# A change to a kernel

A Trainium2 kernel in Tile. Each change is traced through the code before it is run; then its result is given, and at the end why.

## The inputs

From the reference program:

~~~python
D_MODEL = 1024
BATCH = 1
SEQ = 512
DEPTH = 1
POOL_GROUPS = 4
POOL_WINDOWS = (2, 4, 8, 16)
POOL_WIDTH = D_MODEL // 2
POOL_GROUP_DIM = POOL_WIDTH // POOL_GROUPS
N_HEADS = 8
QK_NOPE_DIM = 128
QK_ROPE_DIM = 64
V_DIM = 128
Q_LORA = D_MODEL // 4
KV_LORA = D_MODEL // 8
QK_DIM = QK_NOPE_DIM + QK_ROPE_DIM
ROPE_THETA = 10000.0
Q_BLOCK = 128
D_FF = 4 * D_MODEL
EPS = 1e-6
IN_COLS = POOL_WIDTH + Q_LORA + KV_LORA + QK_ROPE_DIM + 2 * D_MODEL
SPLITS = tuple(np.cumsum([POOL_WIDTH, Q_LORA, KV_LORA, QK_ROPE_DIM, D_MODEL]).tolist())
kernel_name = "hybrid_pool_mla_gated_block"
_drawn_inputs = setup_inputs
def setup_inputs(seed: int = 0) -> dict:
    key = jax.random.key(seed)
    ks = jax.random.split(key, 24)
    L, D = DEPTH, D_MODEL
    def w(k, shape, fan_in):
        return jax.random.normal(k, shape, jnp.float32) * fan_in ** -0.5
    def gain(k, shape):
        return 1.0 + 0.01 * jax.random.normal(k, shape, jnp.float32)
    x = jax.random.normal(ks[0], (BATCH, SEQ, D), jnp.float32)
    offsets = jax.random.randint(ks[1], (BATCH, 1), 0, 1024, jnp.int32)
    positions = (jnp.arange(SEQ, dtype=jnp.int32)[None, :] + offsets).astype(jnp.int32)
    return {
        "x": x,
        "positions": positions,
        "g_mix": gain(ks[2], (L, D)),
        "w_in": w(ks[3], (L, D, IN_COLS), D),
        "b_gate": 0.01 * jax.random.normal(ks[4], (L, 2 * D), jnp.float32),
        "pool_w": w(ks[5], (L, POOL_GROUPS, POOL_GROUP_DIM, POOL_GROUP_DIM), POOL_GROUP_DIM),
        "pool_scale": gain(ks[6], (L, POOL_WIDTH)),
        "w_pool_proj": w(ks[7], (L, POOL_WIDTH, D), POOL_WIDTH),
        "g_q": gain(ks[8], (L, Q_LORA)),
        "w_uq": w(ks[9], (L, Q_LORA, N_HEADS * QK_DIM), Q_LORA),
        "g_kv": gain(ks[10], (L, KV_LORA)),
        "w_ukv": w(ks[11], (L, KV_LORA, N_HEADS * (QK_NOPE_DIM + V_DIM)), KV_LORA),
        "w_attn_proj": w(ks[12], (L, N_HEADS * V_DIM, D), N_HEADS * V_DIM),
        "w_out": w(ks[13], (L, D, D), D),
        "g_mlp": gain(ks[14], (L, D)),
        "w_mlp_in": w(ks[15], (L, D, D_FF), D),
        "w_mlp_out": w(ks[16], (L, D_FF, D), D_FF),
        "g_final": gain(ks[17], (D,)),
    }
def setup_inputs(seed=0):
    import zlib
    import numpy as np
    out = dict(_drawn_inputs(seed))
    spreads = {}
    factors = {'g_mix': 8.0,
     'b_gate': 37.645,
     'pool_scale': 39.856,
     'g_q': 41.95,
     'g_kv': 44.45,
     'g_mlp': 40.453,
     'g_final': 32.812}
    for name, (base, spread) in spreads.items():
        noise = np.random.default_rng([zlib.crc32(name.encode()), seed]).standard_normal(out[name].shape)
        drawn = base * np.exp(spread * noise) if base else spread * noise
        out[name] = __import__('jax').numpy.asarray(drawn.astype(out[name].dtype))
    for name, factor in factors.items():
        out[name] = (out[name] * factor).astype(out[name].dtype)
    return out
~~~

## The kernel

This version passes the check below. Parts that the changes do not touch are left out, as marked.

~~~python
import math
from contextlib import ExitStack
import numpy as np
import concourse.bass as bass
import concourse.tile as tile
from concourse import mybir
from concourse._compat import with_exitstack
from concourse.masks import make_identity, make_causal_mask
F32 = mybir.dt.float32
F32R = mybir.dt.float32r
I32 = mybir.dt.int32
AF = mybir.ActivationFunctionType
# ... lines 13 to 15 left out
P = 128
S = 512
D = 1024
NT = S // P
KD = D // P
# ... lines 21 to 24 left out
QL = 256
KVL = 128
PW = 512
WINDOWS = (2, 4, 8, 16)
FF = 4096
EPS = 1e-6
SCALE = 1.0 / math.sqrt(DN + DR)
C_Q = PW
C_GA = PW + QL + KVL + DR
C_GB = C_GA + D
# ... lines 35 to 41 stand in the diff
                 w_out, g_mlp, w_mlp_in, w_mlp_out, g_final, inv_freq, inv_count, out):
    nc = tc.nc
    def pool(stack, name, bufs=1, space=None, side=None):
        kw = {} if space is None else {"space": space}
        if side is not None:
            kw["side"] = side
        return stack.enter_context(tc.tile_pool(name=name, bufs=bufs, reuse_waits="tile", **kw))
    def f32(ap):
        return ap.bitcast(F32)
    def split(src, hi, lo, lo_eng=None):
        nc.scalar.copy(hi, src)
        (lo_eng or nc.vector).tensor_tensor(out=lo, in0=src, in1=f32(hi), op=ALU.subtract)
    def mm3(acc, whi, wlo, ahi, alo, first, last):
        nc.tensor.matmul(acc, whi, ahi, start=first, stop=False)
        nc.tensor.matmul(acc, whi, alo, start=False, stop=False)
        nc.tensor.matmul(acc, wlo, ahi, start=False, stop=last)
    const = pool(ctx, "const")
    wp = pool(ctx, "wp")
    small = pool(ctx, "small", bufs=4)
    spill = ctx.enter_context(tc.tile_pool(name="spill", bufs=1, space=bass.MemoryType.DRAM))
    ident = const.tile([P, P], F32, name="ident")
    mask = const.tile([P, P], F32, name="mask")
    neghalf = const.tile([P, 2], F32, name="neghalf")
    vec = const.tile([P, 20], F32, name="vec")
    bg, psc = vec[:, :2 * KD], vec[:, 2 * KD:]
    def rstd_of(ms, n, tag):
        v = small.tile([P, n], F32, name=tag + "v", tag=tag + "v")
        nc.vector.tensor_scalar_add(v, ms, EPS)
        r = small.tile([P, n], F32, name=tag + "r", tag=tag + "r")
        nc.gpsimd.tensor_tensor(out=r, in0=v, in1=neghalf[:, :n], op=ALU.pow)
        return r
    nchunk = [0]
# ... lines 74 to 80 stand in the diff
            nc.sync.dma_start(view(raw), src)
        if parts:
            return raw, hi, lo
        split(raw[:, :cols], hi[:, :cols], lo[:, :cols])
        return hi, lo
    def chunk(src, a, b, own=None):
        v = lambda t: t[:, :a * b].rearrange("p (a b) -> p a b", a=a)
        hi, lo = load_chunk([(v, src)], a * b, own=own)
        return v(hi), v(lo)
    w_in_v = w_in.rearrange("(k p) c -> p k c", p=P)
    x_v = x.rearrange("(t p) d -> t p d", p=P)
    def proj_t(acc, w, a_hi, a_lo, k0, k1, kn):
        whi, wlo = w
        for k in range(k0, k1):
            mm3(acc, whi[:, k, :], wlo[:, k, :], a_hi[:, k, :], a_lo[:, k, :], k == 0, k == kn - 1)
    def norm_rows(xt, t, g_bc, tmp, tag):
        junk = tmp.tile([P, D], F32, name=f"{tag}junk{t}", tag="junk", bufs=1)
        ms = small.tile([P, 1], F32, name=f"{tag}ms{t}", tag=tag + "ms")
        nc.scalar.activation(junk, xt, AF.Square, scale=1.0 / math.sqrt(D), accum_out=ms)
        r = rstd_of(ms, 1, tag)
        h = tmp.tile([P, D], F32, name=f"{tag}h{t}", tag="hrow")
        for c in range(2):
            cs = slice(c * 512, (c + 1) * 512)
            nc.vector.scalar_tensor_tensor(out=h[:, cs], in0=xt[:, cs], scalar=r, in1=g_bc[:, cs],
                                           op0=ALU.mult, op1=ALU.mult)
        return h
    def transpose_rows(h, t, hi, lo, psT, tag):
        for half in range(2):
            pt = psT.tile([P, 4, P], F32, name=f"{tag}pt{t}_{half}", tag="T")
            for j in range(4):
                k = half * 4 + j
                nc.tensor.transpose(pt[:, j, :], h[:, k * P:(k + 1) * P], ident)
            dst = (slice(None), slice(half * 4, half * 4 + 4), slice(t * P, (t + 1) * P))
            split(pt, hi[dst], lo[dst])
# ... lines 115 to 127 left out
    qr = lat.tile([P, NT, NH * DR], F32, name="qr")
# ... lines 129 to 131 left out
    NG = FF // P // FFG
    HALF = FFG // 2
    QB = {"11": (0, 0), "12": (1, 0), "21": (0, 1), "22": (1, 1)}
    def block(q, name):
        kh, fh = QB[name]
        c = (q * FFG + fh * HALF) * P
        return w1_v[:, kh * 4:kh * 4 + 4, c:c + HALF * P]
    IN_DRAM = [(q, n) for q in range(NG) for n in ((1, 3, 2, 4) if q == 0 else (1, 3))]
    sums = {(q, n): spill.tile([P, 4, HALF * P], F32, name=f"S{n}_{q}") for q, n in IN_DRAM}
    def sum_copies():
        for q, n in IN_DRAM:
            nc.scalar.dma_start(sums[q, n], block(q, {1: "21", 3: "11", 2: "11", 4: "12"}[n]))
            yield
    def sum_adds():
        for q, n in IN_DRAM:
            src = block(q, "22") if n == 1 else block(q, "21") if n == 3 else sums[q, 1 if n == 2 else 2]
            nc.gpsimd.dma_start(sums[q, n], src, accum_op=ALU.add)
            yield
    copies, adds = sum_copies(), sum_adds()
    psT = pool(early, "psT", bufs=2, space=bass.MemoryType.PSUM)
    psM = pool(early, "psM", bufs=4, space=bass.MemoryType.PSUM)
    psS = pool(early, "psS", bufs=2, space=bass.MemoryType.PSUM)
    vs, qs, hs, vw, ww = {}, {}, {}, {}, {}
    def project_w(h):
        if h % 2 == 0:
# ... lines 157 to 160 left out
            split(vr.rearrange("p a b -> p (a b)"), vwh, vwl)
# ... lines 162 to 167 left out
        split(wr, wh, wl)
        ww[h] = wh, wl
    def project(h):
        if h % 2 == 0:
            vwh, vwl = vw.pop(h)
            v_hi = pj.tile([P, NT, 2 * DV], F32R, name=f"vhi{h}", tag="vhi")
            v_lo = pj.tile([P, NT, 2 * DV], F32R, name=f"vlo{h}", tag="vlo")
            for t2 in range(2):
                ps = psM.tile([P, 2, 2 * DV], F32, name=f"vps{h}_{t2}", tag="mm")
                for j in range(2):
                    tok = slice((2 * t2 + j) * P, (2 * t2 + j + 1) * P)
                    a = ps[:, j, :]
                    nc.tensor.matmul(a, ckv_hi[:, tok], vwh, start=True, stop=False)
                    nc.tensor.matmul(a, ckv_hi[:, tok], vwl, start=False, stop=False)
                    nc.tensor.matmul(a, ckv_lo[:, tok], vwh, start=False, stop=True)
                ts2 = slice(2 * t2, 2 * t2 + 2)
                split(ps, v_hi[:, ts2, :], v_lo[:, ts2, :])
            pt = psT.tile([P, S], F32, name=f"qrt{h}", tag="T")
            for t in range(NT):
                nc.tensor.transpose(pt[:, t * P:(t + 1) * P], qr[:, t, h * DR:(h + 2) * DR], ident)
            for j in range(2):
                q2 = pj.tile([P, S], F32R, name=f"qst{h + j}", tag=f"qst{j}")
                mine, other = slice(j * DR, (j + 1) * DR), slice((1 - j) * DR, (2 - j) * DR)
                nc.scalar.copy(q2[mine], pt[mine])
                nc.vector.tensor_tensor(out=q2[other], in0=pt[mine], in1=f32(q2[mine]), op=ALU.subtract)
                qs[h + j] = q2
                vs[h + j] = v_hi, v_lo
        wh, wl = ww.pop(h)
# ... lines 196 to 199 left out
        ps = psM.tile([P, S], F32, name=f"qps{h}", tag="mm")
        proj_t(ps, (wh, wl), cq_hi, cq_lo, 0, 2, 2)
        nc.scalar.mul(q_hi, ps, SCALE)
        nc.vector.scalar_tensor_tensor(out=q_lo, in0=ps, scalar=SCALE, in1=f32(q_hi),
                                       op0=ALU.mult, op1=ALU.subtract)
        ps = psM.tile([P, S], F32, name=f"kps{h}", tag="mm")
        mm3(ps, wh[:, 2, :], wl[:, 2, :], ckv_hi, ckv_lo, True, True)
        split(ps, k_hi, k_lo)
        hs[h] = q_hi, q_lo, k_hi, k_lo
    with ExitStack() as pre:
# ... lines 210 to 217 left out
        pos_i = tb.tile([P, NT], I32, name="pos_i")
        frq = tb.tile([P, 32], F32, name="frq")
        xs = [tmp.tile([P, D], F32, name=f"x{t}", tag="xt", bufs=4) for t in range(NT)]
        g_bc = tmp.tile([P, D], F32, name="g_bc", tag="g_bc", bufs=1)
# ... lines 222 to 230 left out
        lraw = [load_chunk([(lv, w_in_v[:, 2 * c:2 * c + 2, C_Q:C_Q + LAT])], 2 * LAT, True) for c in range(4)]
        lw = [(lv(hi), lv(lo)) for _, hi, lo in lraw]
# ... lines 233 to 246 left out
        ck, sk, cq, sq = (tb.tile([P, NT, 2, 32], F32, name=n) for n in ("ck", "sk", "cq", "sq"))
        def rotary_tables():
            pos_f = tb.tile([P, NT], F32, name="pos_f")
            nc.vector.tensor_copy(pos_f, pos_i)
            ang = tb.tile([P, NT, 32], F32, name="ang")
            for t in range(NT):
                nc.vector.tensor_scalar_mul(ang[:, t, :], frq, pos_f[:, t:t + 1])
            yield
            kk = tb.tile([P, NT, 32], F32, name="kk")
            magic = 12582912.0
            two_pi = 2.0 * math.pi
            def parts(c, bits):
                got, rest = [], c
                for b in bits:
                    q = 2.0 ** (math.floor(math.log2(abs(rest))) - b + 1)
                    piece = math.floor(rest / q) * q
                    got.append(piece)
                    rest -= piece
                return got + [float(np.float32(rest))]
            for period, bits in ((4096.0 * two_pi, (7, 7, 7)), (two_pi, (8, 12))):
                nc.vector.tensor_scalar(out=kk, in0=ang, scalar1=1.0 / period, scalar2=magic,
                                        op0=ALU.mult, op1=ALU.add)
                nc.vector.tensor_scalar_add(kk, kk, -magic)
                yield
                for n, piece in enumerate(parts(period, bits)):
                    nc.vector.scalar_tensor_tensor(out=ang, in0=kk, scalar=-piece, in1=ang,
                                                   op0=ALU.mult, op1=ALU.add)
                    if n % 2:
                        yield
# ... lines 276 to 278 left out
            neg_abs = tb.tile([P, NT, 32], F32, name="neg_abs")
            nc.vector.scalar_tensor_tensor(out=neg_abs, in0=ang, scalar=-1.0, in1=ang,
                                           op0=ALU.mult, op1=ALU.min)
            yield
            nc.scalar.activation(ck[:, :, 0, :], neg_abs, AF.Sin, bias=hpi)
            nc.scalar.activation(sk[:, :, 1, :], ang, AF.Sin)
            yield
# ... lines 286 to 291 left out
        def latents_mm(t, ks, passes):
            if t not in lat_ps:
                lat_ps[t] = psM.tile([P, 512], F32, name=f"lat{t}", tag="mm"), []
            ps, done = lat_ps[t]
            tok = slice(t * P, (t + 1) * P)
            for k in ks:
                whi, wlo = lw[k // 2]
                for p in passes:
                    h, w = ((h_hi, whi), (h_lo, whi), (h_hi, wlo))[p]
                    done.append(p)
                    nc.tensor.matmul(ps[:, :LAT], h[:, k, tok], w[:, k % 2, :], start=len(done) == 1,
                                     stop=len(done) == 3 * KD)
        def latents_end(t):
            ps = lat_ps.pop(t)[0]
# ... lines 306 to 313 left out
            for a, b, n in ((0, QL, 0), (QL, QL + KVL, 1)):
                nc.vector.scalar_tensor_tensor(out=rf[:, a:b], in0=ps[:, a:b], scalar=r[:, n:n + 1],
                                               in1=gl_bc[:, a:b], op0=ALU.mult, op1=ALU.mult)
# ... lines 317 to 326 left out
        def latents_t(t):
            tok = slice(t * P, (t + 1) * P)
            pt = psS.tile([P, 4, P], F32, name=f"lpt{t}", tag="S")
            for j in range(4):
                nc.tensor.transpose(pt[:, j, :], rows[t][:, j, :], ident)
            split(pt[:, 0:2, :], cq_hi[:, :, tok], cq_lo[:, :, tok])
            split(pt[:, 2, :], ckv_hi[:, tok], ckv_lo[:, tok])
            split(pt[:, 3, :], kr_hi[:, tok], kr_lo[:, tok])
        def square(t):
            junk = tmp.tile([P, D], F32, name=f"n1junk{t}", tag="junk", bufs=1)
            ms = small.tile([P, 1], F32, name=f"n1ms{t}", tag="n1ms")
            nc.scalar.activation(junk, xs[t], AF.Square, scale=1.0 / math.sqrt(D), accum_out=ms)
            return rstd_of(ms, 1, "n1")
        def scale_rows(t, r):
            h = tmp.tile([P, D], F32, name=f"n1h{t}", tag="hrow")
            for c in range(2):
                cs = slice(c * 512, (c + 1) * 512)
                nc.vector.scalar_tensor_tensor(out=h[:, cs], in0=xs[t][:, cs], scalar=r, in1=g_bc[:, cs],
                                               op0=ALU.mult, op1=ALU.mult)
            return h
        def lat_hi(c):
            raw, hi, _ = lraw[c]
            nc.scalar.copy(hi[:, :2 * LAT], raw[:, :2 * LAT])
        def lat_lo(c, eng):
            raw, hi, lo = (t[:, :2 * LAT] for t in lraw[c])
            eng.tensor_tensor(out=lo, in0=raw, in1=f32(hi), op=ALU.subtract)
        def load_u(g):
            W["u", g] = chunk(w_in_v[:, :, g * P:(g + 1) * P], KD, P)
        def pool_in(g):
            ps = psM.tile([P, S], F32, name=f"u{g}", tag="mm")
            whi, wlo = W.pop(("u", g))
            for n, (w, a) in enumerate(((whi, h_hi), (whi, h_lo), (wlo, h_hi))):
# ... lines 359 to 361 left out
            nc.scalar.copy(u, ps)
            cur, step = u, 1
            while step < WINDOWS[g]:
                nxt = tmp2.tile([P, S], F32, name=f"win{g}_{step}", tag="win", bufs=3)
                nc.gpsimd.tensor_copy(nxt[:, :step], cur[:, :step])
                nc.gpsimd.tensor_tensor(out=nxt[:, step:], in0=cur[:, step:], in1=cur[:, :S - step], op=ALU.add)
# ... lines 368 to 391 left out
        def q_rotary(t):
            whi, wlo = qw[0]
            tok = slice(t * P, (t + 1) * P)
            ps = psS.tile([P, 512], F32, name=f"qrps{t}", tag="S")
# ... lines 396 to 418 left out
            ps = psM.tile([P, S], F32, name=f"ga{d}", tag="mm")
# ... lines 420 to 423 left out
        def pool_proj(d):
            c = slice(d % 2 * P, (d % 2 + 1) * P)
            pa = psM.tile([P, S], F32, name=f"pa{d}", tag="mm")
# ... lines 427 to 437 left out
        for _ in range(NWARM):
            nc.tensor.matmul(warm, wz[:, :P], wz, start=True, stop=True)
        rot = rotary_tables()
        C = [(2 * c, 2 * c + 1) for c in range(4)]
        HH, LH, HL = (0,), (1,), (2,)
        next(rot)
        r0 = square(0)
        next(rot)
        h0 = scale_rows(0, r0)
        r1 = square(1)
        next(rot)
        transpose_rows(h0, 0, h_hi, h_lo, psT, "n1")
        next(rot)
        lat_hi(0)
        latents_mm(0, C[0], HH)
# ... lines 453 to 456 left out
        latents_mm(0, C[0], LH)
        latents_mm(0, C[1], HH)
        lat_hi(2)
        transpose_rows(h1, 1, h_hi, h_lo, psT, "n1")
        latents_mm(0, C[1], LH)
        latents_mm(0, C[0], HL)
# ... lines 463 to 465 left out
        latents_mm(0, C[2], HH + LH)
        latents_mm(1, C[0] + C[1], HH)
        latents_mm(0, C[1], HL)
        r2 = square(2)
        latents_mm(1, C[0], LH + HL)
        latents_mm(0, C[3], HH + LH)
        latents_mm(0, C[2], HL)
        next(rot)
        r3 = square(3)
        h2 = scale_rows(2, r2)
        latents_mm(0, C[3], HL)
        latents_mm(1, C[1], LH + HL)
        next(rot)
        transpose_rows(h2, 2, h_hi, h_lo, psT, "n1")
        h3 = scale_rows(3, r3)
        for _ in rot:
            pass
        latents_mm(1, C[2] + C[3], HH + LH + HL)
        latents_end(0)
        transpose_rows(h3, 3, h_hi, h_lo, psT, "n1")
        latents_mm(2, C[0] + C[1], HH + LH + HL)
        latents_end(1)
        latents_mm(2, C[2] + C[3], HH + LH + HL)
        latents_t(0)
        latents_mm(3, C[0] + C[1], HH + LH + HL)
# ... lines 491 to 493 left out
        latents_mm(3, C[2] + C[3], HH + LH + HL)
        load_u(1)
        latents_end(3)
        pv = psT.tile([P, 20], F32, name="pv", tag="T")
        nc.tensor.transpose(pv, vrow, ident[:20, :20])
        nc.vector.tensor_copy(vec, pv)
        nrm.close()
        tmp2 = pool(mixer, "tmp2", bufs=2)
        pool_in(0)
        next(copies)
# ... lines 504 to 507 left out
        next(copies)
# ... lines 509 to 512 left out
        next(copies)
        pool_diff(1)
        load_a(0)
        split(praw, pw_hi, pw_lo)
        pool_in(3)
        next(copies)
# ... lines 519 to 521 left out
        next(copies)
# ... lines 523 to 527 left out
        next(copies)
# ... lines 529 to 533 left out
        next(copies)
# ... lines 535 to 537 left out
        mixer.close()
# ... lines 539 to 542 left out
        next(copies)
# ... lines 544 to 548 left out
        next(copies)
        next(adds)
# ... lines 551 to 553 left out
        next(copies)
# ... lines 555 to 558 left out
        next(adds)
# ... lines 560 to 570 left out
    with ExitStack() as att:
        at = pool(att, "at", bufs=2)
# ... lines 573 to 579 left out
        def scores(h, i):
            q_hi, q_lo, k_hi, k_lo = hs[h]
            q2 = qs[h]
            tok = slice(i * P, (i + 1) * P)
            n = (i + 1) * P
            nn = max(n, 2 * P)
            ps = psS.tile([P, S], F32, name=f"s{h}_{i}", tag="S")
            a = ps[:, :nn]
            nc.tensor.matmul(a, q_hi[:, tok], k_hi[:, :nn], start=True, stop=False)
            nc.tensor.matmul(a, q_hi[:, tok], k_lo[:, :nn], start=False, stop=False)
            nc.tensor.matmul(a, q_lo[:, tok], k_hi[:, :nn], start=False, stop=False)
            nc.tensor.matmul(a, q2[:, tok], kr_hi[:, :nn], start=False, stop=False)
            nc.tensor.matmul(a, q2[:, tok], kr_lo[:, :nn], start=False, stop=True)
            nc.vector.tensor_add(ps[:, tok], ps[:, tok], mask)
            nm = small.tile([P, 1], F32, name=f"nm{h}_{i}", tag="nm")
            nc.vector.tensor_reduce(out=nm, in_=ps[:, :n], axis=AX.X, op=ALU.max, negate=True)
            pr = at.tile([P, n], F32, name=f"p{h}_{i}", tag=f"pr{i}", bufs=1)
            sm = small.tile([P, 1], F32, name=f"sm{h}_{i}", tag="sm")
            nc.scalar.activation(pr, ps[:, :n], AF.Exp, bias=nm, accum_out=sm)
            rs = small.tile([P, 1], F32, name=f"rs{h}_{i}", tag="rs")
# ... lines 600 to 602 left out
        def weights_t(h, i):
            p_hi, p_lo = ps_of[h]
            pr = pr_of.pop((h, i))
            tok = slice(i * P, (i + 1) * P)
            pt = psT.tile([P, NT, P], F32, name=f"ptr{h}_{i}", tag="T")
            for j in range(i + 1):
                nc.tensor.transpose(pt[:, j, :], pr[:, j * P:(j + 1) * P], ident)
            m = min(i + 1, 3)
            split(pt[:, :m, :], p_hi[:, :m, tok], p_lo[:, :m, tok])
            if i == 3:
                split(pt[:, 3, :], p_hi[:, 2, P:2 * P], p_lo[:, 2, P:2 * P])
        def values(h):
            p_hi, p_lo = ps_of.pop(h)
            hs.pop(h)
            v_hi, v_lo = vs[h]
            hv = slice((h % 2) * DV, (h % 2 + 1) * DV)
            po = psM.tile([P, S], F32, name=f"po{h}", tag="mm")
            for j in range(NT):
                q0 = min(j, 2) * P
                a, b = (p[:, j, q0:] if j < 3 else p[:, 2, :2 * P] for p in (p_hi, p_lo))
                mm3(po[:, q0:], v_hi[:, j, hv], v_lo[:, j, hv], a, b, j == 0, j == NT - 1)
            split(po, o_hi[:, h, :], o_lo[:, h, :])
        def gate_b():
            load = lambda d: chunk(w_in_v[:, :, C_GB + d * P:C_GB + (d + 1) * P], KD, P)
            nxt = load(0)
            for d in range(KD):
                wc = nxt
                ps = psM.tile([P, S], F32, name=f"gb{d}", tag="mm")
                for k in range(KD):
                    proj_t(ps, wc, h_hi, h_lo, k, k + 1, KD)
                    if k == 3 and d + 1 < KD:
                        nxt = load(d + 1)
                    if k == KD - 1:
                        gb = at.tile([P, S], F32, name=f"gbs{d}", tag="gbs", bufs=1)
                        nc.scalar.copy(gb, ps)
                        nc.sync.dma_start(gB[:, d, :], gb)
                    yield
        steps = gate_b()
        def fill(n):
            for _ in range(n):
                next(steps)
        for h in range(NH):
# ... lines 645 to 647 left out
            next(adds)
# ... lines 649 to 665 left out
    early.close()
    keep = pool(ctx, "keep", side="right")
    xa = keep.tile([P, NT, D], F32, name="xa")
    mb_hi = keep.tile([P, 3, 4, 256], F32R, name="mb_hi")
    mb_lo = keep.tile([P, 3, 4, 256], F32R, name="mb_lo")
    psM = pool(ctx, "psM3", bufs=6, space=bass.MemoryType.PSUM)
# ... lines 672 to 676 left out
    with ExitStack() as post:
        tmp = pool(post, "tmp3", bufs=2)
        ap_v = w_attn_proj.rearrange("(k p) c -> p k c", p=P)
        for d in range(KD):
            wc = chunk(ap_v[:, :, d * P:(d + 1) * P], KD, P)
# ... lines 682 to 687 left out
            ps = psM.tile([P, S], F32, name=f"bm{d}", tag="mm")
# ... lines 689 to 692 left out
            split(y, y_hi[:, d, :], y_lo[:, d, :])
    heads.close()
    norm = ExitStack()
    tmp = pool(norm, "tmp4", bufs=2)
    def rows_mm(acc, a_hi, a_lo, w_hi, w_lo, first, last, again=False):
        nc.tensor.matmul(acc, a_hi, w_hi, start=first, stop=False, skip_group_check=again)
        nc.tensor.matmul(acc, a_hi, w_lo, start=False, stop=False, skip_group_check=again)
        nc.tensor.matmul(acc, a_lo, w_hi, start=False, stop=last, skip_group_check=again)
    wo_v = w_out.rearrange("(k p) c -> p k c", p=P)
    w2_v = w_mlp_out.rearrange("(k p) c -> p k c", p=P)
    g2 = tmp.tile([P, D], F32, name="g2", tag="g2", bufs=1)
    nc.sync.dma_start(g2, g_mlp.partition_broadcast(P))
    mT = tmp.tile([P, KD, S], F32, name="mT", tag="mT", bufs=1)
# ... lines 706 to 735 stand in the diff
            pt = psT.tile([P, 4, P], F32, name=f"n2pt{t}_{half}", tag="T")
            for j in range(4):
                k = half * 4 + j
                nc.tensor.transpose(pt[:, j, :], hrow[t][:, k * P:(k + 1) * P], ident)
            ks, tok = slice(half * 4, half * 4 + 4), slice(t * P, (t + 1) * P)
            name = f"B{half + 1}{t // 2 + 1}"
# ... lines 742 to 747 stand in the diff
    first = [(d, n) for d in range(2) for n in ("A11", "A12")]
    for c in range(2):
        cs = slice(c * 512, (c + 1) * 512)
        for t in range(NT):
            tok = slice(t * P, (t + 1) * P)
            xr = tmp.tile([P, 512], F32, name=f"xr{c}_{t}", tag="xr")
            nc.sync.dma_start(xr, x_v[t][:, cs])
            acc = psM.tile([P, 512], F32, name=f"wo{c}_{t}", tag="mm")
            for k in range(KD):
                whi, wlo = wo[c, k // 2]
                rows_mm(acc, y_hi[:, k, tok], y_lo[:, k, tok], whi[:, k % 2, :], wlo[:, k % 2, :], k == 0, k == KD - 1)
                if c == 0 and t == NT - 1 and k % 2:
# ... lines 760 to 881 stand in the diff
            row = xa[:, t, cs]
            if acc is not None:
                nc.vector.tensor_add(row, row, acc)
            width = cs.stop - cs.start
            junk = fp.tile([P, 512], F32, name=f"fjunk{t}_{n}", tag="U")
            nc.scalar.activation(junk[:, :width], row, AF.Square, scale=1.0 / math.sqrt(D), accum_out=ms[:, n:n + 1])
            nc.vector.tensor_mul(o[:, cs], row, gf[:, cs])
            nc.vector.tensor_add(v, v, ms[:, n:n + 1])
        def end():
            r = small.tile([P, 1], F32, name=f"fr{t}", tag="fr")
            nc.gpsimd.tensor_tensor(out=r, in0=v, in1=neghalf[:, 0:1], op=ALU.pow)
            nc.vector.tensor_scalar_mul(o[:, 512:], o[:, 512:], r)
            nc.sync.dma_start(out[t * P:(t + 1) * P, 512:], o[:, 512:])
            nc.scalar.activation(o[:, :512], o[:, :512], AF.Copy, scale=r)
            nc.sync.dma_start(out[t * P:(t + 1) * P, :512], o[:, :512])
# ... lines 897 to 1010 stand in the diff
            add(C[1, 1][:, t, :], V5[:, t, :])
            add(C[2, 0][:, t, :], U[:, t, :])
# ... lines 1013 to 1023 stand in the diff
    import concourse.bacc as bacc
    from concourse.bass_utils import run_bass_kernel_spmd
    nc = bacc.Bacc("TRN2", target_bir_lowering=False, num_devices=1)
    arrays, args = {}, []
    def give(name, a):
        arrays[name] = a
        args.append(nc.dram_tensor(name, a.shape, mybir.dt.from_np(a.dtype), kind="ExternalInput").ap())
    for name in _INS:
        a = np.ascontiguousarray(inputs[name])
        give(f"in_{name}", a[0] if name != "g_final" else a)
# ... lines 1034 to 1036 left out
    args.append(nc.dram_tensor("out_0", (S, D), F32, kind="ExternalOutput").ap())
# ... lines 1038 to 1040 left out
    return r.results[0]["out_0"].reshape(1, S, D)
~~~

## The check

Each version is built for the chip and then run in the instruction-level simulator with its race detector on. The run must end, and the outputs must be finite and agree with the reference within bounds. A version can fail by a data race, a semaphore race, a deadlock, NaN or inf, wrong values, a read of memory that it has not written, or a refusal by the build. The simulator fills memory that was never written with NaN and refuses most reads of bytes that still belong to an earlier tile. Tile gives a tile its slot at its first write; tiles of one tag take their slots in the order in which the code first writes them, while other ready work may be reordered; a deadlock over slots is found when the kernel is built. The race detector takes semaphore waits and drains, with what follows from them, as order. Queue order serves between TensorE's matmuls and transposes, except in the row-tile case below; on another engine it does not order a compute instruction's write after an earlier compute instruction's read, whatever the distance. It also counts as data races, when nothing orders them, two engines on one PSUM bank and 32-partition quadrant, reads included; two matmuls from different row tiles of one tiling mode into one bank and quadrant; and two Pool instructions in which different Q7 cores both read or both write the same 16 partitions, the cores being counted from each operand's start partition. A wait on an engine's compute instruction covers its earlier compute instructions. Most reads of SBUF or PSUM bytes last written under another tensor's name are refused, padding included.

## Change 1, to the kernel above

~~~diff
--- before.py
+++ after.py
@@ -35,7 +35,7 @@
 LAT = QL + KVL + DR
 FFG = 8
 NWARM = 4
-NRAW = 4
+LEAD = 3
 @with_exitstack
 def block_kernel(ctx: ExitStack, tc: tile.TileContext, x, positions, g_mix, w_in, b_gate,
                  pool_w, pool_scale, w_pool_proj, g_q, w_uq, g_kv, w_ukv, w_attn_proj,
@@ -74,7 +74,7 @@
     def load_chunk(srcs, cols, parts=False, own=None):
         n = nchunk[0]
         nchunk[0] += 1
-        raw = wp.tile([P, 1024], F32, name=f"raw{n}", tag="raw", bufs=NRAW)
+        raw = wp.tile([P, 1024], F32, name=f"raw{n}", tag=f"raw{n % 4}", bufs=1)
         hi = (own or wp).tile([P, 1024], F32R, name=f"whi{n}", tag="whi", bufs=4)
         lo = (own or wp).tile([P, 1024], F32R, name=f"wlo{n}", tag="wlo", bufs=4)
         for view, src in srcs:
@@ -706,30 +706,9 @@
     wp2 = pool(norm, "wp2")
     order = ExitStack()
     order.enter_context(tc.manual_schedule(engines=ENGINES))
-    hrow, wo, up_w, chain = {}, {}, {}, {}
+    hrow, wo, up_w = {}, {}, {}
     def load_out(c, k2):
         wo[c, k2] = chunk(wo_v[:, 2 * k2:2 * k2 + 2, c * 512:(c + 1) * 512], 2, 512)
-    def load_form(q, d, name, own=None):
-        v = lambda t: t.rearrange("p (a b) -> p a b", a=4)
-        cols = slice(d * 256, (d + 1) * 256)
-        n = name[0] == "S" and (q, int(name[1]))
-        if n in sums or not n:
-            src = (sums[n] if n else block(q, name[1:]))[:, :, cols]
-            raw = fp.tile([P, 1024], F32, name=f"XA{q}_{d}", tag="X", bufs=1) if q and name == "A11" else None
-            if raw is not None:
-                nc.sync.dma_start(v(raw), src)
-            else:
-                raw, hi, lo = load_chunk([(v, src)], 1024, True, own=own)
-        else:
-            raw = chain[q, d]
-            nc.gpsimd.dma_start(v(raw), block(q, {"S2": "11", "S4": "12"}[name])[:, :, cols], accum_op=ALU.add)
-        if (name == "A11" and q) or raw is chain.get((q, d)):
-            up_w[q, d, name] = pair_of(raw, 4)
-        else:
-            split(raw, hi, lo)
-            up_w[q, d, name] = v(hi), v(lo)
-        if name == "S1" and q:
-            chain[q, d] = raw
     M = {n: (mb_hi[:, i], mb_lo[:, i]) for i, n in enumerate(("B11", "B21", "B22"))}
     def transpose_norm(t):
         for half in range(2):
@@ -742,6 +721,9 @@
             if name != "B12":
                 hi, lo = (v[:, :, t % 2 * P:(t % 2 + 1) * P] for v in M[name])
                 split(pt, hi, lo)
+            yield ks, tok, pt
+    def keep_rows(blocks):
+        for ks, tok, pt in blocks:
             nc.scalar.copy(mT[:, ks, tok], pt)
     for k2 in range(4):
         load_out(0, k2)
@@ -760,122 +742,207 @@
                     load_out(1, k // 2)
             nc.vector.tensor_add(xa[:, t, cs], xr, acc)
             if c == 1:
+                blocks = list(transpose_norm(t - 1)) if t else []
                 hrow[t] = norm_rows(xa[:, t, :], t, g2, tmp, "n2")
-                if t:
-                    transpose_norm(t - 1)
-                load_form(0, *first[t], own=wp2)
+                keep_rows(blocks)
+                d, n = first[t]
+                up_w[0, d, n] = chunk(block(0, n[1:])[:, :, d * 256:(d + 1) * 256], 4, 256, own=wp2)
     mid.close()
     mf = pool(ctx, "mf", side="right")
     t_hi = mf.tile([P, 4, 4, 256], F32R, name="t_hi")
     t_lo = mf.tile([P, 4, 4, 256], F32R, name="t_lo")
     M.update({f"T{i + 1}": (t_hi[:, i], t_lo[:, i]) for i in range(4)})
-    def up_mm(q, d, name, form, acc, fresh=False):
-        whi, wlo = up_w.pop((q, d, name))
+    def up_mm(w, form, acc, fresh=False):
+        whi, wlo = w
         bhi, blo = M[form]
         for j in range(2):
             js = slice(j * P, (j + 1) * P)
             for k in range(4):
-                for n, (w, b) in enumerate(((whi, bhi), (whi, blo), (wlo, bhi))):
-                    nc.tensor.matmul(acc[:, j, :], w[:, k, js], b[:, k, :], start=fresh and j + k + n == 0,
+                for n, (u, b) in enumerate(((whi, bhi), (whi, blo), (wlo, bhi))):
+                    nc.tensor.matmul(acc[:, j, :], u[:, k, js], b[:, k, :], start=fresh and j + k + n == 0,
                                      stop=j == 1 and k == 3 and n == 2, skip_group_check=not fresh)
     def bank(name, ps=psM, tag="mm"):
         return ps.tile([P, 2, 256], F32, name=name, tag=tag)
-    def start_up(q, d, ps=psM, tag="mm"):
-        a = bank(f"a{q}_{d}", ps, tag)
-        up_mm(q, d, "A11", "B11", a, fresh=True)
-        b = bank(f"b{q}_{d}")
-        nc.scalar.copy(b, a)
-        return a, b
-    ab = [start_up(0, 0), start_up(0, 1)]
-    transpose_norm(3)
+    banks = {}
+    def fork(q, d, new, old):
+        banks[q, d, new] = bank(f"{new}{q}_{d}")
+        for j in range(2):
+            nc.scalar.copy(banks[q, d, new][:, j, :], banks[q, d, old][:, j, :])
     for d in range(2):
-        up_mm(0, d, "A12", "B21", ab[d][0])
+        banks[0, d, "a"] = bank(f"a0_{d}")
+        up_mm(up_w[0, d, "A11"], "B11", banks[0, d, "a"], fresh=True)
+        fork(0, d, "b", "a")
+    keep_rows(transpose_norm(3))
+    for d in range(2):
+        up_mm(up_w[0, d, "A12"], "B21", banks[0, d, "a"])
     B = {f"B{k + 1}{c + 1}": mT[:, 4 * k:4 * k + 4, c * 256:(c + 1) * 256] for k in range(2) for c in range(2)}
     tf = [tmp.tile([P, 4, 256], F32, name=f"tf{i}", tag="tf") for i in range(4)]
-    nc.vector.tensor_sub(tf[0], B["B11"], B["B12"])
-    split(tf[0], *M["T1"])
-    nc.vector.scalar_tensor_tensor(out=tf[1], in0=tf[0], scalar=-1.0, in1=B["B22"], op0=ALU.mult, op1=ALU.subtract)
-    split(tf[1], *M["T2"])
-    nc.vector.tensor_sub(tf[2], B["B22"], B["B12"])
-    split(tf[2], *M["T3"])
-    nc.vector.scalar_tensor_tensor(out=tf[3], in0=tf[1], scalar=-1.0, in1=B["B21"], op0=ALU.mult, op1=ALU.subtract)
-    split(tf[3], *M["T4"])
-    order.close()
+    def row_form(i):
+        if i == 0:
+            nc.vector.tensor_sub(tf[0], B["B11"], B["B12"])
+        elif i == 2:
+            nc.vector.tensor_sub(tf[2], B["B22"], B["B12"])
+        else:
+            nc.vector.scalar_tensor_tensor(out=tf[i], in0=tf[i // 2], scalar=-1.0, in1=B["B22" if i == 1 else "B21"],
+                                           op0=ALU.mult, op1=ALU.subtract)
+        split(tf[i], *M[f"T{i + 1}"])
+    A11, S3, S1, S2, A22, A12 = range(1, 7)
+    A21 = S4 = 0
+    UP_ORDER = ((0, "A11"), (0, "S1"), (0, "A12"), (1, "S1"), (1, "A11"), (0, "S2"), (0, "S3"), (0, "A22"), (1, "S2"),
+                (0, "S4"), (1, "A12"), (1, "S3"), (1, "S4"), (1, "A22"))
+    FIRST_ORDER = tuple((d, n) for d, n in ((0, "S1"), (1, "S1"), (0, "S2"), (0, "S3"), (0, "S4"), (0, "A22"), (1, "S2"),
+                                            (1, "S3"), (1, "S4"), (1, "A22")))
+    DOWN_ORDER = (("1", A11, "11"), ("7", S3, "T3"), ("5", S1, "T1"), ("3", S4, "22"),
+                  ("6", S2, "T2"), ("2", A12, "21"), ("4", A22, "T4"))
+    CHAIN = ("raw0", "X")
+    PLAIN = ("raw1", "raw2", "raw3")
+    chunks, plain = [], 0
+    for q in range(NG):
+        for d, n in UP_ORDER if q else FIRST_ORDER:
+            cols = slice(d * 256, (d + 1) * 256)
+            follows = q and n in ("S2", "S4")
+            if follows:
+                src = [block(q, "11" if n == "S2" else "12")]
+            else:
+                src = [sums[q, int(n[1])] if n[0] == "S" else block(q, n[1:])]
+            chained = q and n in ("S1", "S2", "S4")
+            chunks.append(dict(key=(q, d, n), a=4, src=[v[:, :, cols] for v in src], follows=follows,
+                               slot=CHAIN[1 - d] if chained else PLAIN[plain % 3]))
+            plain += not chained
+        f0 = q * FFG
+        for name, form, n in DOWN_ORDER:
+            for h in range(2):
+                k1, k2 = (slice(f0 + kh * HALF + 2 * h, f0 + kh * HALF + 2 * h + 2) for kh in range(2))
+                c1, c2 = slice(0, 512), slice(512, 1024)
+                Bq = {"11": w2_v[:, k1, c1], "12": w2_v[:, k1, c2], "21": w2_v[:, k2, c1], "22": w2_v[:, k2, c2]}
+                src = {"T1": [Bq["12"]], "T2": [Bq["22"]], "T4": [Bq["21"]], "T3": [Bq["12"], Bq["22"]]}.get(n) or [Bq[n]]
+                chained = n in ("11", "T1", "T2", "T4")
+                chunks.append(dict(key=(q, h, n), a=2, src=src, follows=n in ("T1", "T2", "T4"),
+                                   slot=CHAIN[1 - h] if chained else PLAIN[plain % 3]))
+                plain += not chained
+    for i, c in enumerate(chunks):
+        c["next"] = next((e for e in chunks[i + 1:] if e["slot"] == c["slot"]), None)
+    def load(c):
+        if not c["follows"]:
+            own = c["slot"] == "X"
+            c["raw"] = (fp if own else wp).tile([P, 1024], F32, name="r" + "_".join(map(str, c["key"])),
+                                                tag=c["slot"], bufs=1)
+        v = c["raw"].rearrange("p (a b) -> p a b", a=c["a"])
+        for n, src in enumerate(c["src"]):
+            if n or c["follows"]:
+                nc.gpsimd.dma_start(v, src, accum_op=ALU.add)
+            else:
+                nc.sync.dma_start(v, src)
+    pair, npair = {}, [0]
+    def prepare():
+        if npair[0] == len(chunks):
+            return
+        c = chunks[npair[0]]
+        npair[0] += 1
+        hi = wp.tile([P, 1024], F32R, name=f"xhi{npair[0]}", tag="whi", bufs=4)
+        lo = wp.tile([P, 1024], F32R, name=f"xlo{npair[0]}", tag="wlo", bufs=4)
+        split(c["raw"], hi, lo)
+        pair[c["key"]] = [t.rearrange("p (a b) -> p a b", a=c["a"]) for t in (hi, lo)]
+        if c["next"]:
+            if c["next"]["follows"]:
+                c["next"]["raw"] = c["raw"]
+            load(c["next"])
+    early_slots = {}
+    for c in chunks:
+        early_slots.setdefault(c["slot"], c)
+    for slot in PLAIN:
+        load(early_slots[slot])
+    row_form(0)
+    prepare()
+    row_form(1)
+    prepare()
+    row_form(2)
+    prepare()
+    row_form(3)
     norm.close()
     psT_stack.close()
     psU = pool(ctx, "psU", bufs=2, space=bass.MemoryType.PSUM)
-    A11, S3, S1, S2, A22, A12 = range(1, 7)
-    A21 = S4 = 0
     rp = pool(ctx, "rp", side="right")
     fp = pool(ctx, "fp")
-    npair = [0]
-    def pair_of(raw, a=2):
-        npair[0] += 1
-        hi = wp.tile([P, 1024], F32R, name=f"xhi{npair[0]}", tag="whi", bufs=4)
-        lo = wp.tile([P, 1024], F32R, name=f"xlo{npair[0]}", tag="wlo", bufs=4)
-        split(raw, hi, lo)
-        return [t.rearrange("p (a b) -> p a b", a=a) for t in (hi, lo)]
+    for slot in CHAIN:
+        load(early_slots[slot])
     U, V5 = (fp.tile([P, 2, 512], F32, name=n, tag=n) for n in ("U", "V5"))
-    C = {(1, c): xa[:, 2:4, c * 512:(c + 1) * 512] for c in range(2)}
-    C.update({(2, c): xa[:, 0:2, c * 512:(c + 1) * 512] for c in range(2)})
+    C = {(r, c): xa[:, 2 * r - 2:2 * r, c * 512:(c + 1) * 512] for r in (1, 2) for c in range(2)}
     forms = {}
-    def up(q, d):
-        F = fp.tile([P, 7, 2, 256], F32, name=f"F{q}_{d}", tag="F", bufs=1)
-        r_hi = rp.tile([P, 7, 2, 256], F32R, name=f"rhi{q}_{d}", tag="rhi", bufs=2)
-        r_lo = rp.tile([P, 7, 2, 256], F32R, name=f"rlo{q}_{d}", tag="rlo", bufs=2)
-        forms[q, d] = r_hi, r_lo
-        def need(*names):
-            for n in names:
-                if (q, d, n) not in up_w:
-                    load_form(q, d, n)
+    def up(q, d, n):
+        key = q, d
+        def f_tile():
+            if key not in forms:
+                forms[key] = (fp.tile([P, 7, 2, 256], F32, name=f"F{q}_{d}", tag="F", bufs=1),
+                              rp.tile([P, 7, 2, 256], F32R, name=f"rhi{q}_{d}", tag="rhi", bufs=2),
+                              rp.tile([P, 7, 2, 256], F32R, name=f"rlo{q}_{d}", tag="rlo", bufs=2))
+            return forms[key]
         def relu2(slot, src, sign=1.0):
+            F = f_tile()[0]
             nc.scalar.activation(F[:, slot], src, AF.Relu, scale=sign)
             nc.scalar.activation(F[:, slot], F[:, slot], AF.Square)
         def pairs(a, b):
+            F, r_hi, r_lo = f_tile()
             split(F[:, a:b], r_hi[:, a:b], r_lo[:, a:b])
-        if q:
-            need("A11")
-            a, b = start_up(q, d, psU, "up")
-        else:
-            a, b = ab[d]
-        need("S1")
-        e = bank(f"e{q}_{d}", psU, "up")
-        up_mm(q, d, "S1", "T1", e, fresh=True)
-        e_sb = F[:, S1]
-        nc.scalar.copy(e_sb, e)
-        need("S2")
-        up_mm(q, d, "S2", "T2", b)
-        c = bank(f"c{q}_{d}")
-        nc.scalar.copy(c, b)
-        if q:
-            need("A12")
-            up_mm(q, d, "A12", "B21", a)
-        relu2(A21, a)
-        need("S3")
-        up_mm(q, d, "S3", "T3", c)
-        v = bank(f"d{q}_{d}")
-        nc.scalar.copy(v, c)
-        need("S4")
-        up_mm(q, d, "S4", "B22", b)
-        nc.vector.tensor_add(F[:, A12], e_sb, c)
-        nc.vector.tensor_add(F[:, A11], e_sb, b)
-        relu2(A12, F[:, A12], -1.0)
-        relu2(A11, F[:, A11])
-        flat = F.rearrange("p f j c -> p f (j c)")
-        nc.vector.tensor_sub(flat[:, S3], flat[:, A21], flat[:, A11])
-        pairs(A11, S3 + 1)
-        need("A22")
-        up_mm(q, d, "A22", "T4", v)
-        relu2(A22, v, -1.0)
-        nc.vector.tensor_sub(flat[:, S1], flat[:, A21], flat[:, A22])
-        nc.vector.tensor_sub(flat[:, S2], flat[:, S1], flat[:, A11])
-        nc.vector.tensor_add(flat[:, S4], flat[:, A12], flat[:, S2])
-        pairs(S1, S2 + 1)
-        pairs(S4, S4 + 1)
-        pairs(A22, A12 + 1)
+        def bk(x):
+            return banks[q, d, x]
+        w = pair.pop((q, d, n))
+        if n == "A11":
+            banks[q, d, "a"] = bank(f"a{q}_{d}", psU, "up")
+            up_mm(w, "B11", bk("a"), fresh=True)
+            prepare()
+            fork(q, d, "b", "a")
+        elif n == "S1":
+            banks[q, d, "e"] = bank(f"e{q}_{d}", psU, "up")
+            up_mm(w, "T1", bk("e"), fresh=True)
+            prepare()
+        elif n == "A12":
+            up_mm(w, "B21", bk("a"))
+            prepare()
+        elif n == "S2":
+            up_mm(w, "T2", bk("b"))
+            prepare()
+            fork(q, d, "c", "b")
+        elif n == "S3":
+            up_mm(w, "T3", bk("c"))
+            prepare()
+            fork(q, d, "v", "c")
+            F = f_tile()[0]
+            nc.vector.tensor_add(F[:, A22], F[:, S1], bk("c"))
+            relu2(A22, F[:, A22], -1.0)
+        elif n == "A22":
+            up_mm(w, "T4", bk("v"))
+            prepare()
+            relu2(A12, bk("v"), -1.0)
+        elif n == "S4":
+            up_mm(w, "B22", bk("b"))
+            prepare()
+            F = f_tile()[0]
+            nc.vector.tensor_add(F[:, A21], F[:, S1], bk("b"))
+            relu2(A21, F[:, A21])
+        if n == ("A12" if d or not q else "S1") if q else n == "S2":
+            nc.scalar.copy(f_tile()[0][:, S1], bk("e"))
+        if n == "A12" or (not q and n == "S2"):
+            relu2(A11, bk("a"))
+            pairs(A11, A11 + 1)
+        F = forms[key][0] if key in forms else None
+        if n == "S4":
+            flat = F.rearrange("p f j c -> p f (j c)")
+            nc.vector.tensor_sub(flat[:, S3], flat[:, A21], flat[:, A11])
+            pairs(S3, S3 + 1)
+            nc.vector.tensor_sub(flat[:, S1], flat[:, A21], flat[:, A22])
+            nc.vector.tensor_sub(flat[:, S2], flat[:, S1], flat[:, A11])
+            pairs(S1, S2 + 1)
+        done.add((q, d, n))
+        if n in ("S4", "A22") and {(q, d, "S4"), (q, d, "A22")} <= done:
+            flat = F.rearrange("p f j c -> p f (j c)")
+            nc.vector.tensor_add(flat[:, S4], flat[:, A12], flat[:, S2])
+            pairs(S4, S4 + 1)
+            pairs(A22, A12 + 1)
+    done = set()
     def finish(t, gf):
         ms = small.tile([P, 4], F32, name=f"fms{t}", tag="fms")
-        o = wp.tile([P, D], F32, name=f"fo{t}", tag="raw", bufs=NRAW)
+        o = wp.tile([P, D], F32, name=f"fo{t}", tag=f"raw{(t + 1) % 4}", bufs=1)
         v = small.tile([P, 1], F32, name=f"fv{t}", tag="fv")
         nc.vector.memset(v, EPS)
         def piece(n, cs, acc):
@@ -897,114 +964,81 @@
         return piece, end
     def add(dst, src, op=ALU.add):
         nc.vector.tensor_tensor(out=dst, in0=dst, in1=src, op=op)
+    def into(dst, acc, op=ALU.add):
+        for t in range(2):
+            add(dst[:, t, :], acc[t], op)
+    def set_or_add(q, dst, acc):
+        for t in range(2):
+            if q == 0:
+                nc.scalar.copy(dst[:, t, :], acc[t])
+            else:
+                add(dst[:, t, :], acc[t])
     def down(q):
-        f0, last = q * FFG, q == NG - 1
-        B = {}
-        for name, kh, c in (("11", 0, 0), ("12", 0, 1), ("22", 1, 1), ("21", 1, 0)):
-            for h in range(2):
-                k = f0 + kh * HALF + 2 * h
-                B[name, h] = w2_v[:, k:k + 2, c * 512:(c + 1) * 512]
-        X = {}
-        def fetch(name):
-            for h in range(2):
-                own = (name, h) == ("11", 0)
-                X[name, h] = (fp if own else wp).tile([P, 1024], F32, name=f"X{name}_{q}_{h}",
-                                                      tag="X" if own else "raw", bufs=1 if own else NRAW)
-                nc.sync.dma_start(X[name, h].rearrange("p (a b) -> p a b", a=2), B[name, h])
-        def plus(name, src):
-            for h in range(2):
-                nc.gpsimd.dma_start(X[name, h].rearrange("p (a b) -> p a b", a=2), B[src, h], accum_op=ALU.add)
-        fetch("11")
-        fetch("12")
-        plus("12", "22")
-        fetch("22")
-        fetch("21")
-        banks, ws = {}, {}
-        steps = (("1", A11, "11", "12"), ("7", S3, "12", None), ("5", S1, "11", "22"), ("3", S4, "22", None),
-                 ("6", S2, "11", "21"), ("2", A12, "21", None), ("4", A22, "11", None))
-        def prepare(i):
-            ws[i] = [pair_of(X[steps[i][2], h]) for h in range(2)]
-            if steps[i][3]:
-                plus(steps[i][2], steps[i][3])
+        last = q == NG - 1
+        acc_of = {}
         def one(acc, fi, t, j, w, cs, again):
             ts = slice(t * P, (t + 1) * P)
-            r_hi, r_lo = forms[q, j // 2]
-            w_hi, w_lo = w[j // 2]
+            _, r_hi, r_lo = forms[q, j // 2]
+            w_hi, w_lo = w
             rows_mm(acc[:, cs], r_hi[:, fi, j % 2, ts], r_lo[:, fi, j % 2, ts], w_hi[:, j % 2, cs], w_lo[:, j % 2, cs],
                     j == 0 and not again, j == HALF - 1, again)
         def product(i, onto=None, ps=psM, tag="mm"):
-            name, form = steps[i][:2]
+            name, form, n = DOWN_ORDER[i]
             if onto:
-                acc = banks[onto]
+                acc = acc_of[onto]
             else:
-                acc = banks[name] = [ps.tile([P, 512], F32, name=f"P{name}_{q}_{t}", tag=tag) for t in range(2)]
-            w = ws.pop(i)
+                acc = acc_of[name] = [ps.tile([P, 512], F32, name=f"P{name}_{q}_{t}", tag=tag) for t in range(2)]
             for h in range(2):
+                w = pair.pop((q, h, n))
                 for t in range(2):
                     for j in (2 * h, 2 * h + 1):
                         one(acc[t], form, t, j, w, slice(0, 512), bool(onto))
+                prepare()
             return acc
-        def into(dst, acc, op=ALU.add):
-            for t in range(2):
-                add(dst[:, t, :], acc[t], op)
-        def set_or_add(dst, acc):
-            for t in range(2):
-                if q == 0:
-                    nc.scalar.copy(dst[:, t, :], acc[t])
-                else:
-                    add(dst[:, t, :], acc[t])
-        prepare(0)
-        prepare(1)
         p1 = product(0)
         if last:
             into(C[1, 0], p1)
         else:
-            set_or_add(U, p1)
-        prepare(2)
+            set_or_add(q, U, p1)
         p7 = product(1)
         into(C[2, 1], p7)
         into(C[2, 0], p7, ALU.subtract)
-        prepare(3)
         p5 = product(2, ps=psU if last else psM, tag="up" if last else "mm")
         if last:
             into(C[2, 1], p5)
         else:
-            set_or_add(V5, p5)
-        prepare(4)
+            set_or_add(q, V5, p5)
         p3 = product(3, onto="5" if last else None)
         into(C[1, 1], p3)
-        prepare(5)
         p6 = product(4, onto="1" if last else None)
-        if last:
-            into(C[1, 1], p6, ALU.subtract)
-            into(C[2, 1], p6, ALU.subtract)
-        else:
+        if not last:
             into(U, p6)
-        prepare(6)
-        if last:
-            into(C[2, 0], p6)
-        p2 = product(5, onto=None if last else "1")
-        if not last:
+            p2 = product(5, onto="1")
             into(C[1, 0], p2)
             into(C[2, 0], product(6))
             return
         gf = fp.tile([P, D], F32, name="gf", tag="F", bufs=1)
         nc.sync.dma_start(gf, g_final.partition_broadcast(P))
-        done = {t: finish(t, gf) for t in range(NT)}
+        into(C[1, 1], p6, ALU.subtract)
+        into(C[2, 1], p6, ALU.subtract)
+        into(C[2, 0], p6)
+        end = {t: finish(t, gf) for t in range(NT)}
+        for t in (0, 1):
+            end[t][0](0, slice(512, 1024), None)
+        p2 = product(5)
+        for t in (0, 1):
+            end[t][0](1, slice(0, 512), p2[t])
+            end[t][1]()
         for t in (2, 3):
-            done[t][0](0, slice(512, 1024), None)
-            done[t][0](1, slice(0, 512), p2[t - 2])
-            done[t][1]()
-        for t in (0, 1):
-            done[t][0](0, slice(512, 1024), None)
-        w = ws.pop(6)
+            end[t][0](0, slice(512, 1024), None)
+        w = [pair.pop((q, h, "T4")) for h in range(2)]
         for t in range(2):
             for n, cs in enumerate((slice(0, 512),) if t == 0 else (slice(0, 256), slice(256, 512))):
-                bank = psM.tile([P, 512], F32, name=f"P4_{q}_{t}_{n}", tag="mm")
+                acc = psM.tile([P, 512], F32, name=f"P4_{q}_{t}_{n}", tag="mm")
                 for j in range(HALF):
-                    one(bank, A22, t, j, w, cs, False)
-                done[t][0](1 + n, cs, bank[:, cs])
-            done[t][1]()
+                    one(acc, A22, t, j, w[j // 2], cs, False)
+                end[2 + t][0](1 + n, cs, acc[:, cs])
+            end[2 + t][1]()
     def flush():
         for t in range(2):
             add(C[1, 1][:, t, :], U[:, t, :], ALU.subtract)
@@ -1013,11 +1047,12 @@
             add(C[2, 1][:, t, :], U[:, t, :], ALU.subtract)
             add(C[2, 1][:, t, :], V5[:, t, :])
     for q in range(NG):
-        for d in range(2):
-            up(q, d)
+        for d, n in UP_ORDER if q else FIRST_ORDER:
+            up(q, d, n)
         if q == NG - 1:
             flush()
         down(q)
+    order.close()
 _INS = ["x", "positions", "g_mix", "w_in", "b_gate", "pool_w", "pool_scale", "w_pool_proj", "g_q",
         "w_uq", "g_kv", "w_ukv", "w_attn_proj", "w_out", "g_mlp", "w_mlp_in", "w_mlp_out", "g_final"]
 def kernel(**inputs):
~~~

### Trace

1. Hunks, in order.
 - `NRAW` goes and `LEAD = 3` comes. `raw` becomes four one-slot tags `raw0..raw3`.
 - `load_form` and `chain` go.
 - `transpose_norm` becomes a generator, and `keep_rows` copies to `mT` later.
 - The first four up weights come through `chunk(..., own=wp2)`.
 - `start_up` becomes `banks`/`fork`, and `row_form(i)` replaces straight code.
 - A list `chunks`, with `load` and `prepare`, feeds all the other MLP weights.
 - The manual order now runs to the end.
 - `up` is split per weight, and the form slots and rows of `C` are relabelled.
 - `down` and `finish` follow the new labels.

2. Tags `raw0..3`, `bufs=1`. Chunk n waits for chunk n-4. Each printed ordinary `load_chunk` splits at once. The `lraw` four are split by `lat_hi`/`lat_lo`; the printed order starts with `lat_hi(0)`, and some calls are left out. Four consecutive numbers take four different tags, and the four old slots were filled by the same four tiles. Bytes are unchanged at 4 × 4 KiB. Other uses of `NRAW` would lie in left-out lines; no printed one remains.

3. `list(transpose_norm(t - 1))` leaves two `pt` tiles alive at once, over `norm_rows`. Does tag `T` have two slots? The line for this `psT` is left out. psM3 takes 6 of 8 banks, and psU with 2 replaces psT when it closes, which fits two. `keep_rows(blocks)` frees both before the next call. `hrow[t-1]` is read by the transposes before `hrow[t]` comes, two slots. For t=3 the generator is consumed half by half.

4. Up weights at q=0: `first[t]` runs (0,A11),(0,A12),(1,A11),(1,A12). wp2 holds four pairs with four slots per tag. They are used before `norm.close()`.

5. Slots in `chunks`. At q=0, `q and ...` gives 0, so all ten first chunks are plain: raw1, raw2, raw3, and so on, with (1,A22) on raw1. Down at q=0: "11" h=0 takes X and h=1 takes raw0. T1, T2, T4 follow on the same slot. At q≥1, d=0 S1, S2, S4 take X and d=1 raw0, in this order in `UP_ORDER`. The contents: S2 adds block 11 onto S1 and S4 adds 12, as the removed dict `{"S2": "11", "S4": "12"}`. In down, 11+12, then +22, then +21, and T3 = 12+22; these are the removed `plus` calls.

6. Is `raw` loaded before each split? `prepare` splits chunk i, then loads `c["next"]`. The first in each slot comes from `early_slots`. The three prepares before `fp` exists handle indices 0–2, whose nexts are raw1..raw3; `fp if own else wp` then touches only wp. X is loaded after `fp = pool(...)`. An accumulating DMA over `c["raw"]` comes after the split that reads it, and a chunk's split comes after the DMA; both are tracked dependencies on one tile of one name. The DMA accumulate is issued on gpsimd, which the Trainium skill requires for it.

7. Lead and pair slots. Three prepares go first; every branch of `up` has one, and `product` one per h. Consuming index k prepares k+3. Tags `whi`/`wlo` have four slots: three waiting plus the one in use. The fifth allocation takes the first pair's slot, whose matmuls are earlier in the program. The `wo[1, ·]` pairs, four of them in the same tag, are last read in the c=1 loop, before the first prepare. In the last down, 14 chunks: after product(4), indices 0–12 are prepared; product(5) prepares 13 (T4, h=1), before `pair.pop((q, h, "T4"))`.

8. `finish` tiles: t=0 raw1, t=1 raw2, t=2 raw3, t=3 raw0. Could raw0 be claimed before T4 h=1 is split? Tiles 0 and 1 are first written before product(5), when the plain chunks 10 and 11 are already split; 2 and 3 are written after product(5), when raw0's last split is in the program. Closed by the order of `p2 = product(5)` and `for t in (2, 3)`.

9. PSUM, q=0: a0,b0,a1,b1 take 4 of 6. (0,S2) adds c0 to make 5, then a0 ends. (0,S3) adds v0: b0,a1,b1,c0,v0, then c0 ends. (0,S4) and (0,A22) leave a1,b1. The e tiles fill psU's two. At q≥1: a0,e0 in psU; e0 is copied at S1 and a0 ends at A12, before e1 and a1. Psm peaks at b0,b1,c0,v0. Down holds P1 for `onto="1"` plus at most two more pairs, six.

10. Accumulating after a ScalarE copy in `fork`: the bits of the bank must be set. The skill says ScalarE writes leave the bits alone, and a matmul without the start flag adds where they are set. Forks always go to psM3. Its earlier tiles (`bm`, `wo`, products, `a`) end with all 512 columns on 128 partitions written by matmuls. A `fresh` group clears once at j=k=n=0 and then writes both halves. The 256-wide `P4` groups come only at the very end. So the bits are set for every fork.

11. F with `bufs=1`. q=0: F0_0 is born at (0,S2) and ends at (0,A22); F0_1 is born at (1,S2). q≥1: F_0 is born at (0,S1), since the conditional parses as `(n == ...) if q else n == "S2"`, and ends at (0,S4), position 9. F_1 is born at (1,A12), position 10; (1,S2) at 8 does not touch F. Slot S1 holds e until A22 (at S3) and A21 (at S4) have read it; only then is it overwritten. S3 precedes S4 for each d, and A11 is set at A12, or at S2 for q=0. S4 and A22 meet through `done` in either order. All seven pairs get written: 1, 2, 3–4, 0, 5–6.

12. Values. a is the first ff half on tokens 0–1, e+b first half on tokens 2–3, -(e+c) second half on 2–3, -v second half on 0–1. Old labels gave tokens 2–3 row 1; new ones give row 1 to tokens 0–1: A11=a, A12=-v, A21=e+b, A22=-(e+c). `C` has rows 1 at `xa[:, 0:2]`. The S formulas are the same in labels. In the tail p2 goes to t=0,1 and P4 to `end[2 + t]`, which agrees; columns 512+ of C[1,1] and C[2,1] are complete after P3 and P6.

13. `row_form`: tf1 from tf0, tf3 from tf1 by `i // 2`; two slots of `tf` serve: tf2 follows tf0's last reader, the split of tf1's source, and tf3 takes tf2's slot after its split. Same signs as the removed lines. T forms sit in `mf`, which survives `norm.close()`.

14. Does the longer manual order jam? Each slot claim found above waits only on accesses earlier in the program, so program order itself is a schedule that completes. `order.close()` stands after the last `down`; pools were already closed inside the manual region before (`mid.close()`).

15. Forecast: no fault met. The riskiest new access is the matmul onto the ScalarE-copied fork bank; it is closed by psM3's earlier full-bank groups. Residual doubt lies in left-out lines (psT's slots, other raw users) and the builder under the longer manual order. A pass is expected.

Verdict before the run: it passes the check (chance of passing: 77 in 100).

### Result

The version passed the check.

## Why change 1 passed

A near version deadlocked:

~~~text
DeadlockException: Deadlock detected!
Tile fo0_6551 (needed by I-6568, InstTensorTensor from kernel.py::955) is waiting for a slot of tag 'raw0' of pool 'wp' (bufs=1); all of that tag's slots are held by r3_1_11_6182.
If the tiles on a line above must be live at the same time, raise bufs= for their tag or give some of them another tag.
  line 1073, in kernel: with tile.TileContext(nc) as tc:
~~~

From that version to this one:

~~~diff
--- before.py
+++ after.py
@@ -943,5 +943,5 @@
     def finish(t, gf):
         ms = small.tile([P, 4], F32, name=f"fms{t}", tag="fms")
-        o = wp.tile([P, D], F32, name=f"fo{t}", tag=f"raw{t}", bufs=1)
+        o = wp.tile([P, D], F32, name=f"fo{t}", tag=f"raw{(t + 1) % 4}", bufs=1)
         v = small.tile([P, 1], F32, name=f"fv{t}", tag="fv")
         nc.vector.memset(v, EPS)
~~~

The riskiest place is the output tile of `finish`, which takes over a one-slot `raw` tag while the weight chain still uses one.

With `raw{t}`, `fo0` asks for `raw0`. The message says `raw0` is held by `r3_1_11`: the q=3, h=1 "11" chunk, on `CHAIN[1 - h]`, which is `raw0`. T1, T2 and T4 inherit that tile through `c["next"]["raw"] = c["raw"]`. Its last reader is the T4 h=1 split. Before `product(5)`, 3 + 5·2 = 13 of the 14 chunks are split, so that split is still to come, in the first `prepare()` of `product(5)`. `fo0`'s first write, `tensor_mul`, stands before `product(5)`. The write needs the slot, and the slot needs a split placed after the write. Likely the manual order, now held until `order.close()` after the last `down`, keeps the split from moving forward (not run without it).

`tag=f"raw{(t + 1) % 4}"` gives `fo0` raw1 and `fo1` raw2. In the last `down`, raw1 ends with the "21" h=1 chunk (index 11) and raw2 with "22" h=1 (index 7), both already split. `fo3`, on raw0, is first written after `product(5)`.

The message names the tile that holds the slot and the write that waits for it; that the slot stays held until that tile's last access is how Tile releases a tile.

On a chip. No chip run of this version is shown, and a pass in the simulator leaves that open.

The trace in hindsight. Step 8 decided it: it asked whether raw0 could be claimed before T4 h=1 is split, and answered with the actual tags and the place of `product(5)`. Its count of plain chunks 10 and 11 recounts correctly, as do step 7's three-ahead lead and indices 0–12.

Step 13 has one false phrase: "tf0's last reader, the split of tf1's source". The last reader of `tf[0]` is the `scalar_tensor_tensor` that makes `tf[1]`, after `split(tf[0])`. The slot conclusion stands. Step 15 calls the matmul onto a ScalarE-copied bank a new access, which is false: the removed `start_up` and `up` already copied `a` to `b`, `b` to `c` and `c` to `v` with `nc.scalar.copy` and then ran matmuls without a start flag onto the copies.

Step 3 inferred two slots for tag `T` from the bank counts, since the pool's own line is left out, and step 2 rested partly on unseen `raw` users. The pass settles both doubts for build and simulator, along with step 14's about the longer manual order.

To carry over. When a tile takes over a one-slot tag inside a manually ordered region, find the last reader of the tile that holds the slot, inherited uses included, and check that it stands before the new tile's first write.
